# A change to a kernel

A Trainium2 kernel in Tile for eight cores. Each change is traced through the code before it is run; then its result is given, and at the end why.

## The inputs

From the reference program:

~~~python
D_MODEL = 1024
BATCH = 1
SEQ = 512
DEPTH = 1
HEAD_DIM = 64
D_MIX = D_MODEL
NSA_WIDTH = D_MIX // 2
NSA_HEADS = NSA_WIDTH // HEAD_DIM
NSA_KV_HEADS = 2
NSA_GQA = NSA_HEADS // NSA_KV_HEADS
KV_WIDTH = NSA_KV_HEADS * HEAD_DIM
CMP_BLOCK = 32
CMP_STRIDE = 16
CMP_HIDDEN = 2 * HEAD_DIM
SEL_BLOCK = 64
SEL_TOPK = 16
WINDOW = 512
Q_BLOCK = 64
N_BRANCH = 3
RWKV_WIDTH = D_MIX - NSA_WIDTH
RWKV_HEADS = RWKV_WIDTH // HEAD_DIM
DECAY_LORA = 64
AAA_LORA = 64
GATE_LORA = 128
D_FF = 4 * D_MODEL
RMS_EPS = 1e-6
GN_EPS = HEAD_DIM * 1e-5
NEG_BIG = -1e30
FORCED_SCORE = 1e6
NSA_SIZES = (NSA_WIDTH,) + (KV_WIDTH,) * 6 + (NSA_HEADS * N_BRANCH,)
RWKV_SIZES = (RWKV_WIDTH,) * 3 + (DECAY_LORA, AAA_LORA, GATE_LORA)
NSA_COLS = sum(NSA_SIZES)
RWKV_COLS = sum(RWKV_SIZES)
D_IN_PROJ = NSA_COLS + RWKV_COLS
kernel_name = 'hybrid_nsa_rwkv7_layer'
_first_inputs = setup_float32
_narrow_inputs = setup_float32
~~~

The reference program's inputs, by name, type and shape, before any split over the cores:

~~~text
x: bfloat16 [1, 512, 1024]
ln_mix_g: bfloat16 [1, 1024]
w_in: bfloat16 [1, 1024, 3096]
nsa_gate_b: bfloat16 [1, 24]
q_norm_g: bfloat16 [1, 64]
kc_norm_g: bfloat16 [1, 64]
ks_norm_g: bfloat16 [1, 64]
kw_norm_g: bfloat16 [1, 64]
cmp_k_pos: bfloat16 [1, 32, 64]
cmp_k_w1: bfloat16 [1, 2048, 128]
cmp_k_w2: bfloat16 [1, 128, 64]
cmp_v_pos: bfloat16 [1, 32, 64]
cmp_v_w1: bfloat16 [1, 2048, 128]
cmp_v_w2: bfloat16 [1, 128, 64]
rwkv_mu: bfloat16 [1, 1792]
rwkv_w0: bfloat16 [1, 512]
rwkv_w2: bfloat16 [1, 64, 512]
rwkv_a0: bfloat16 [1, 512]
rwkv_a2: bfloat16 [1, 64, 512]
rwkv_g2: bfloat16 [1, 128, 512]
rwkv_k_k: bfloat16 [1, 512]
rwkv_k_a: bfloat16 [1, 512]
rwkv_r_k: bfloat16 [1, 8, 64]
rwkv_lnx_w: bfloat16 [1, 512]
rwkv_lnx_b: bfloat16 [1, 512]
w_out: bfloat16 [1, 1024, 1024]
ln_ffn_g: bfloat16 [1, 1024]
w_ff1: bfloat16 [1, 1024, 4096]
w_ff2: bfloat16 [1, 4096, 1024]
~~~

## The kernel

This version passes the check below. Parts that the changes do not touch are left out, as marked.

~~~python
import numpy as np
import ml_dtypes
import concourse.bass as bass
from concourse import mybir
F32 = mybir.dt.float32
BF = mybir.dt.bfloat16
AF = mybir.ActivationFunctionType
OP = mybir.AluOpType
AX = mybir.AxisListType
T = 512
D = 1024
C1 = -0.5 * float(np.exp(-0.5))
NEG = -1.0e30
EIGHT = ("core_a", "core_b", "hbm")
def input_shard_spec():
    return {
        "nsa_gate_b": (None, EIGHT),
        "rwkv_w0": (None, EIGHT),
        "rwkv_a0": (None, EIGHT),
        "rwkv_w2": (None, None, EIGHT),
        "rwkv_a2": (None, None, EIGHT),
        "rwkv_g2": (None, None, EIGHT),
# ... lines 23 to 32 left out
    ident = np.eye(128)
# ... lines 34 to 53 left out
    full = np.zeros((8, 128, 512 + 128), np.float32)
# ... lines 55 to 59 left out
def kernel(tc, ins, outs):
# ... lines 61 to 75 left out
    ):
        def bank(tag, bufs, dt=F32, p=128, f=512):
            return ps.tile([p, f], dt, name=tag, tag=tag, bufs=bufs)
        def mm(**kw):
            return bank("mm", 4, **kw)
        def cb(**kw):
            return bank("cb", 4, **kw)
        cst = keep.tile([128, 1152], BF, name="cst")
        tab = keep.tile([128, 640], F32, name="tab")
        valid = keep.tile([128, 4, 32], BF, name="valid")
        ident = cst[:, 0:128]
# ... lines 87 to 93 left out
        wo = keep.tile([128, 8, 1024], BF, name="wo")
        f1 = keep.tile([128, 8, 2048], BF, name="f1")
        f2 = keep.tile([128, 16, 1024], BF, name="f2")
        xres = keep.tile([128, 1024], BF, name="xres")
        mine = keep.tile([128, 4, 2, 128], BF, name="mine")
        va = keep.tile([128, 8], F32, name="va")
        vec = keep.tile([128, 46], F32, name="vec")
        eps = keep.tile([128, 4], F32, name="eps")
        zer = keep.tile([128, 128], BF, name="zer")
        nc.gpsimd.memset(zer[:], 0.0)
        onesb = keep.tile([128, 4], BF, name="onesb")
        nc.gpsimd.memset(onesb[:], 1.0)
        onesf = keep.tile([128, 64], F32, name="onesf")
# ... lines 107 to 113 left out
        warm = sb.tile([128, 512], BF, name="warm", tag="sqy")
        nc.gpsimd.memset(warm[:], 0.5)
        xt_ = [pr.tile([128, 1024], BF, name="x", tag="x", bufs=4) for _ in range(4)]
        xd = ins["x"][0].rearrange("(t p) d -> p t d", p=128)
        gbc = pr.tile([128, 1024], BF, name="gbc")
        wi = ins["w_in"][0].rearrange("(k p) c -> p k c", p=128)
        w_lo = pr.tile([128, 8, 128], BF, name="w_lo")
        w_xg = pr.tile([128, 8, 128], BF, name="w_xg")
        w_kq = pr.tile([128, 8, 2, 64], BF, name="w_kq")
        w_vr = pr.tile([128, 8, 2, 64], BF, name="w_vr")
        w_ks = sb.tile([128, 8, 2, 64], BF, name="w_ks")
        w_kv = sb.tile([128, 8, 2, 64], BF, name="w_kv")
        w_tm = sb.tile([128, 8, 131], BF, name="w_tm")
        R0 = 1304
        ra = pr.tile([8, 128], BF, name="ra")
        rb_ = sb.tile([46, 128], BF, name="rb")
# ... lines 130 to 152 left out
        w2d = sb.tile([128, 2, 64], BF, name="w2d")
        nc.gpsimd.dma_start(out=w2d[0:64, 0, :], in_=ins["rwkv_w2"][0])
        nc.gpsimd.dma_start(out=w2d[64:128, 0, :], in_=ins["rwkv_a2"][0])
        g2 = sb.tile([128, 64], BF, name="g2")
# ... lines 157 to 162 left out
        cw1 = sb.tile([128, 2, 16, 128], BF, name="cw1")
        cw2 = sb.tile([128, 2, 64], BF, name="cw2")
        for j, kv in enumerate("kv"):
            dma(out=cw1[:, j], in_=ins[f"cmp_{kv}_w1"][0].rearrange("(a p) c -> p a c", p=128))
            dma(out=cw2[:, j], in_=ins[f"cmp_{kv}_w2"][0])
        dma(out=tab[:], in_=tab_d[bass.ds(pid, 1), :, :].rearrange("a p c -> (a p) c"))
        dma(out=valid[:], in_=val_d[:, :].rearrange("p (t n) -> p t n", t=4))
        gb = sb.tile([128, 3], BF, name="gb")
        dma(out=gb[:], in_=ins["nsa_gate_b"][0:1, :].broadcast_to([128, 3]))
        dma(out=wo[0:64], in_=ins["w_out"][0, 0:512].rearrange("(r p) c -> p r c", p=64))
        dma(out=wo[64:128], in_=ins["w_out"][0, 512:1024].rearrange("(r p) c -> p r c", p=64))
# ... lines 174 to 180 left out
        ss = sb.tile([128, 4], F32, name="ss")
        rsd = sb.tile([128, 4], F32, name="rsd")
        xT = sb.tile([128, 8, 512], BF, name="xT")
        junk = pr.tile([128, 1024], BF, name="junk", bufs=1)
        ENG = mybir.EngineType
        b13 = []
        def proj_tiles2(p, parts, toks):
            for o, ws in parts:
                for t in toks:
                    i = t % 2
                    for k in range(8):
                        for p0, w in ws:
                            m = w.shape[-1]
                            nc.tensor.matmul(p[p0 : p0 + m, o + i * 128 : o + i * 128 + 128], lhsT=w[:, k, :], rhs=xT[:, k, t * 128 : t * 128 + 128], start=(k == 0), stop=(k == 7))
        def proj13(hf, toks):
            proj_tiles2(b13[hf], ((0, [(0, w_lo)]), (256, [(0, w_kq[:].rearrange("p k a c -> p k (a c)"))])), toks)
        region = tc.manual_schedule(engines={ENG.PE, ENG.Activation, ENG.DVE, ENG.Pool})
        region.__enter__()
# ... lines 199 to 206 left out
        nc.gpsimd.tensor_copy(w2d[:, 1, :], w2d[:, 0, :])
        b13.append(mm())
        b13.append(mm())
        for t in range(4):
            pt = cb(dt=BF, f=1024)
            for k in range(8):
                nc.tensor.transpose(pt[:, k * 128 : k * 128 + 128], xt_[t][:, k * 128 : k * 128 + 128], ident)
            if t < 2:
                for _ in range(2):
                    nc.tensor.matmul(pwm[:], lhsT=xt_[t][:, 0:128], rhs=xt_[t][:, 0:512], start=True, stop=True)
            ptv = pt[:].rearrange("p (k c) -> p k c", k=8)
            if t == 3:
                nc.vector.tensor_copy(xT[:, :, t * 128 : t * 128 + 128], ptv)
            else:
                nc.scalar.copy(xT[:, :, t * 128 : t * 128 + 128], ptv)
            if t == 2:
                proj13(0, (0,))
        pv = cb(dt=BF, f=64)
        nc.tensor.transpose(pv[:, 0:8], ra[:], ident[0:8, 0:8])
        nc.vector.tensor_copy(va[:], pv[:, 0:8])
        omu = keep.tile([128, 4], F32, name="omu")
        nc.vector.tensor_scalar(out=omu[:], in0=va[:, 0:4], scalar1=-1.0, scalar2=1.0, op0=OP.mult, op1=OP.add)
        gs = keep.tile([128, 4], F32, name="gs")
# ... lines 230 to 232 left out
        hb = keep.tile([128, 2], F32, name="hb")
# ... lines 234 to 238 left out
        def rdma(**kw):
            i1 = nc.gpsimd.dma_start(**kw)
            tc.add_manual_dep(i1.ins, last_pow.ins.name, nosync(), reason="after the norms")
# ... lines 242 to 251 left out
        for nm, pool in (("z3", pr), ("z4", pr), ("z1", sb), ("z2", sb)):
            zs[nm] = pool.tile([128, 512], F32, name=nm)
        bnd = pr.tile([128, 4], F32, name="bnd")
        def shift_mix(p, n0, n, rows, j, nm, prev=None):
            z = zs[nm][rows]
            nc.scalar.activation(z[:, n0 : n0 + n], p, AF.Identity, scale=omu[rows, j : j + 1])
            nc.vector.scalar_tensor_tensor(out=z[:, n0 + 1 : n0 + n], in0=p[:, 0 : n - 1], scalar=va[rows, j : j + 1], in1=z[:, n0 + 1 : n0 + n], op0=OP.mult, op1=OP.add)
            if prev is not None:
                nc.vector.scalar_tensor_tensor(out=z[:, n0 : n0 + 1], in0=prev, scalar=va[rows, j : j + 1], in1=z[:, n0 : n0 + 1], op0=OP.mult, op1=OP.add)
            return z[:, n0 : n0 + n]
        f32t = lambda nm, p=128, pool=pr: pool.tile([p, 512], F32, name=nm)
        lo = pr.tile([128, 512], BF, name="lo")
        thw, tha, e2, ea = (f32t(n) for n in ("thw", "tha", "e2", "ea"))
        gf, tg_ = tha, zs["z4"]
        sg = sb.tile([128, 512], BF, name="sg")
        ones = pr.tile([128, 256], F32, name="ones")
        nc.gpsimd.memset(ones[:], 1.0)
        Ls = pr.tile([128, 513], F32, name="Ls")
        nc.gpsimd.memset(Ls[:, 0:1], 0.0)
        wst = sb.tile([64, 4], F32, name="wst")
        sqk = pr.tile([128, 512], BF, name="sqk")
        ssk = pr.tile([128, 4], F32, name="ssk")
        rsk = pr.tile([128, 4], F32, name="rsk")
        bk = sb.tile([128, 4, 128], BF, name="bk")
        ar = sb.tile([128, 4, 2, 128], BF, name="ar")
        vb = pr.tile([128, 512], BF, name="vb")
        vt = sb.tile([128, 4, 64], BF, name="vt")
        bkt = sb.tile([128, 4, 128], BF, name="bkt")
        tanhs = []
        c4 = lambda ap: ap.rearrange("p (c t) -> p c t", t=128)
        def window(ap, n):
            return bass.AP(tensor=ap.tensor, offset=ap.offset, ap=[list(ap.ap[0]), [128, 2], [1, n]])
        d1 = pr.tile([128, 4, 129], F32, name="d1")
        qf = sb.tile([128, 512], F32, name="qf")
        def head_a(hf):
            s = 256 * hf
            hs = slice(s, s + 256)
            cs = slice(2 * hf, 2 * hf + 2)
            pb_ = b13[hf]
            if hf == 0:
                nc.vector.tensor_copy(bnd[:, 0:1], pb_[:, 255:256])
                nc.vector.tensor_copy(bnd[0:64, 1:2], pb_[0:64, 511:512])
            z3 = shift_mix(pb_[:, 0:256], s, 256, slice(0, 128), 2, "z3", bnd[:, 0:1] if hf else None)
            tanhs.append(nc.scalar.activation(lo[0:64, hs], z3[0:64], AF.Tanh))
            nc.vector.tensor_copy(lo[64:128, hs], z3[64:128])
            z1 = shift_mix(pb_[0:64, 256:512], s, 256, slice(0, 64), 0, "z1", bnd[0:64, 1:2] if hf else None)
            nc.scalar.activation(sqk[0:64, hs], z1, AF.Square, scale=va[0:64, 4:5])
            nc.gpsimd.tensor_copy(zs["z1"][64:128, hs], z1)
            pwa, pab = cb(), cb()
            nc.tensor.matmul(pwa[:, 0:256], lhsT=w2d[0:64].rearrange("p a c -> p (a c)"), rhs=lo[0:64, hs], start=True, stop=True)
            nc.tensor.matmul(pab[:, 0:256], lhsT=w2d[64:128].rearrange("p a c -> p (a c)"), rhs=lo[64:128, hs], start=True, stop=True)
            tanhs.append(nc.scalar.activation(thw[:, hs], pwa[:, 0:256], AF.Tanh, scale=0.5, bias=hb[:, 0:1]))
            tanhs.append(nc.scalar.activation(tha[:, hs], pab[:, 0:256], AF.Tanh, scale=0.5, bias=hb[:, 1:2]))
            nc.scalar.copy(qf[64:128, hs], pb_[64:128, 256:512])
        def head_a2(hf):
            s = 256 * hf
            cs = slice(2 * hf, 2 * hf + 2)
            psk = cb()
            for i in range(2):
                nc.tensor.matmul(psk[:, i : i + 1], lhsT=sqk[0:64, s + i * 128 : s + i * 128 + 128], rhs=pairones[0:64, 0:1], start=True, stop=True)
            nc.vector.tensor_scalar(out=ssk[:, cs], in0=psk[:, 0:2], scalar1=1e-24, scalar2=None, op0=OP.max)
            nc.gpsimd.tensor_tensor(out=rsk[:, cs], in0=ssk[:, cs], in1=eps[:, 2:4], op=OP.pow)
        prks = {}
        def head_b1(hf):
            s = 256 * hf
            hs = slice(s, s + 256)
            cs = slice(2 * hf, 2 * hf + 2)
            z1 = zs["z1"][:, hs]
            dg = pr.tile([128, 2, 128], F32, name="dg", bufs=2)
            nc.vector.tensor_scalar(out=dg[:, 0, :], in0=ident, scalar1=rsk[:, 2 * hf : 2 * hf + 1], scalar2=None, op0=OP.mult)
            nc.scalar.activation(dg[:, 1, :], ident, AF.Identity, scale=rsk[:, 2 * hf + 1 : 2 * hf + 2])
            prk = cb()
            nc.tensor.matmul(prk[0:64, 0:256], lhsT=onesf[:], rhs=dg[:].rearrange("p a t -> p (a t)"), start=True, stop=True)
            prks[hf] = prk
        def head_b2(hf):
            s = 256 * hf
            hs = slice(s, s + 256)
            cs = slice(2 * hf, 2 * hf + 2)
            z1 = zs["z1"][:, hs]
            prk = prks[hf]
            nc.vector.tensor_tensor_scan(out=Ls[:, 1 + s : 257 + s], data0=thw[:, hs], data1=ones[:], initial=Ls[:, s : s + 1] if hf else 0.0, op0=OP.add, op1=OP.add)
            mid = c4(Ls[:, 1 + s : 257 + s])[:, :, 63:64]
            nc.vector.tensor_tensor(out=d1[:, cs, :], in0=window(Ls[:, s : s + 257], 129), in1=mid.broadcast_to([128, 2, 129]), op=OP.subtract)
            nc.scalar.activation(e2[:, hs], d1[:, cs, 1:129], AF.Exp, scale=-C1)
            nc.scalar.activation(ea[0:64, hs], d1[0:64, cs, 0:128], AF.Exp, scale=C1)
            nc.scalar.activation(ea[64:128, hs], d1[64:128, cs, 1:129], AF.Exp, scale=C1)
            nc.gpsimd.tensor_scalar(out=gf[:, hs], in0=tha[:, hs], scalar1=gs[:, 0:1], scalar2=gs[:, 1:2], op0=OP.mult, op1=OP.add)
            nc.vector.tensor_tensor(out=gf[:, hs], in0=gf[:, hs], in1=e2[:, hs], op=OP.mult)
            nc.vector.scalar_tensor_tensor(out=z1[0:64], in0=z1[0:64], scalar=va[0:64, 4:5], in1=prk[0:64, 0:256], op0=OP.mult, op1=OP.mult)
            nc.vector.tensor_tensor(out=bk[:, cs], in0=c4(z1), in1=c4(gf[:, hs]), op=OP.mult)
            nc.vector.scalar_tensor_tensor(out=ar[0:64, cs, 0, :], in0=c4(z1[0:64]), scalar=-1.0, in1=c4(ea[0:64, hs]), op0=OP.mult, op1=OP.mult)
            nc.vector.tensor_copy(ar[64:128, cs, 0, :], ar[0:64, cs, 0, :])
        def r_part(hf):
            s = 256 * hf
            hs = slice(s, s + 256)
            cs = slice(2 * hf, 2 * hf + 2)
            z2 = zs["z2"][:, hs]
            nc.vector.tensor_tensor(out=ar[64:128, cs, 1, :], in0=c4(z2[64:128]), in1=c4(ea[64:128, hs]), op=OP.mult)
            nc.scalar.copy(ar[0:64, cs, 1, :], ar[64:128, cs, 1, :])
        i64 = ident[0:64, 0:64]
        v2 = lambda ap: ap.rearrange("p (c a) -> p c a", c=2)
        def evac(dst, src, eng):
            if eng == 0:
                nc.vector.tensor_copy(dst, src)
            else:
                nc.scalar.copy(dst, src)
        class H:
            pass
        hv = [H(), H()]
        def tl(name, *shape):
            tag = {"ee20": "q40", "ee21": "q41", "ee40": "q80", "ee41": "q81", "ee0": "q20", "ee1": "q21", "xa10": "s10", "xa11": "s11", "xa20": "s20", "xa21": "s21", "xa30": "s30", "xa31": "s31"}.get(name, name)
            return md.tile([128, *shape], BF, name=name, tag=tag)
        sqn = {"q2": 0, "q4": 1, "q8": 0, "ee2": 0, "ee4": 1}
        def squares(h, src, name, want=(0, 1)):
            dst = tl(name + str(h.i), 2, 2, 128)
            p = cb()
            for i in range(2):
                for a in want:
                    nc.tensor.matmul(p[:, i * 256 + a * 128 : i * 256 + a * 128 + 128], lhsT=src(i, 1 - a), rhs=src(i, a), start=True, stop=True)
            pv_ = p[:].rearrange("p (c a t) -> p c a t", c=2, a=2)
            if len(want) == 2:
                evac(dst[:], pv_, (sqn[name] + h.i + 1) % 2)
            else:
                evac(dst[:, :, want[0], :], pv_[:, :, want[0], :], (sqn[name] + h.i + 1) % 2)
            return dst
        def apply(h, lhs, rhs, name, add=True):
            dst = tl(name + str(h.i), 2, 128)
            p = cb()
            for i in range(2):
                o = p[:, i * 128 : i * 128 + 128]
                nc.tensor.matmul(o, lhsT=lhs(i), rhs=rhs[:, i], start=True, stop=True)
            pv_ = p[:, 0:256].rearrange("p (c t) -> p c t", c=2)
            if add:
                nc.vector.tensor_tensor(out=dst[:], in0=pv_, in1=rhs[:], op=OP.add)
            else:
                nc.vector.tensor_copy(dst[:], pv_)
            return dst
        def s_pre(h):
            pt = cb()
            for i in range(2):
                c = 2 * h.i + i
                nc.tensor.matmul(pt[:, 128 + i * 128 : 256 + i * 128], lhsT=bk[:, c, :], rhs=ident, start=True, stop=True)
                nc.tensor.matmul(pt[:, i * 64 : i * 64 + 64], lhsT=vb[0:64, c * 128 : c * 128 + 128], rhs=center[0:64, 0:64], start=True, stop=True)
            cs = slice(2 * h.i, 2 * h.i + 2)
            nc.scalar.copy(vt[:, cs], v2(pt[:, 0:128]))
            nc.scalar.copy(bkt[:, cs], v2(pt[:, 128:384]))
        def s_mats(h):
            h.dd, h.oo, h.ak, h.rk, h.rb = (tl(n + str(h.i), 2, k * 128) for n, k in (("dd", 2), ("oo", 1), ("ak", 1), ("rk", 1), ("rb", 1)))
            pA = cb()
            for i in range(2):
                c = 2 * h.i + i
                nc.tensor.matmul(pA[:, i * 128 : i * 128 + 128], lhsT=bk[0:64, c], rhs=ar[0:64, c, 0], start=True, stop=True)
                nc.tensor.matmul(pA[:, 256 + i * 128 : 384 + i * 128], lhsT=ar[0:64, c, 0], rhs=bk[0:64, c], start=True, stop=True)
            nc.vector.tensor_tensor(out=h.dd[:].rearrange("p a (c t) -> p a c t", c=2), in0=pA[:].rearrange("p (a c t) -> p a c t", a=2, c=2), in1=m_dd.rearrange("p (a t) -> p a t", a=2).unsqueeze(2).broadcast_to([128, 2, 2, 128]), op=OP.mult)
            nc.scalar.copy(h.oo[:], v2(pA[:, 256:512]))
            nc.gpsimd.tensor_tensor(out=h.oo[:], in0=h.oo[:], in1=m_off.unsqueeze(1).broadcast_to([128, 2, 128]), op=OP.mult)
        def s_mats2(h):
            pB, pC = cb(), cb()
            for i in range(2):
                c = 2 * h.i + i
                nc.tensor.matmul(pB[:, i * 256 : i * 256 + 256], lhsT=bk[64:128, c], rhs=ar[64:128, c].rearrange("p a t -> p (a t)"), start=True, stop=True)
                nc.tensor.matmul(pC[:, i * 128 : i * 128 + 128], lhsT=bk[0:64, c], rhs=ar[0:64, c, 1], start=True, stop=True)
            raw = md.tile([128, 3, 2, 128], BF, name="raw", bufs=1)
            nc.scalar.copy(raw[:, 0:2], pB[:].rearrange("p (c a t) -> p a c t", c=2, a=2))
            nc.scalar.copy(raw[:, 2], v2(pC[:, 0:256]))
            bc = lambda m: m.unsqueeze(1).broadcast_to([128, 2, 128])
            nc.gpsimd.tensor_tensor(out=h.ak[:], in0=raw[:, 0], in1=bc(m_us), op=OP.mult)
            nc.gpsimd.tensor_tensor(out=h.rb[:], in0=raw[:, 2], in1=bc(m_ui), op=OP.mult)
            nc.gpsimd.tensor_tensor(out=h.rk[:], in0=raw[:, 1], in1=bc(m_ui), op=OP.mult)
        def s_q2(h):
            h.q2 = squares(h, lambda i, a: h.dd[:, 1 - a, i * 128 : i * 128 + 128], "q2")
            h.s1 = tl("s1" + str(h.i), 2, 128)
            nc.gpsimd.tensor_tensor(out=h.s1[:], in0=v2(h.dd[:, 0]), in1=ident.unsqueeze(1).broadcast_to([128, 2, 128]), op=OP.add)
        def s_xr(h):
            h.xr = tl("xr" + str(h.i), 2, 128)
            p = cb()
            for i in range(2):
                c = 2 * h.i + i
                nc.tensor.matmul(p[:, i * 128 : i * 128 + 64], lhsT=ar[0:64, c, 0], rhs=i64, start=True, stop=True)
                nc.tensor.matmul(p[:, i * 128 + 64 : i * 128 + 128], lhsT=h.ak[:, i], rhs=vt[:, c], start=True, stop=True)
            nc.scalar.copy(h.xr[:], v2(p[:, 0:256]))
        def s_q4(h):
            h.q4 = squares(h, lambda i, a: h.q2[:, i, a], "q4")
            h.s2 = apply(h, lambda i: h.q2[:, i, 0], h.s1, "s2")
        def s_q8(h):
            h.q8 = squares(h, lambda i, a: h.q4[:, i, a], "q8", want=(0,))
            h.s3 = apply(h, lambda i: h.q4[:, i, 0], h.s2, "s3")
        def s_s4(h):
            h.s4 = apply(h, lambda i: h.q8[:, i, 0], h.s3, "s4")
        def s_ee(h):
            h.ee = tl("ee" + str(h.i), 2, 2, 128)
            p = cb()
            for i in range(2):
                nc.tensor.matmul(p[:, i * 256 : i * 256 + 128], lhsT=h.s4[:, i], rhs=h.oo[:, i], start=True, stop=True)
                nc.tensor.matmul(p[:, i * 256 + 128 : i * 256 + 256], lhsT=h.oo[:, i], rhs=h.s4[:, i], start=True, stop=True)
            evac(h.ee[:], p[:].rearrange("p (c a t) -> p c a t", c=2, a=2), h.i)
            h.x1 = apply(h, lambda i: h.s4[:, i], h.xr, "xa1", add=False)
        def s_ee2(h):
            h.ee2 = squares(h, lambda i, a: h.ee[:, i, a], "ee2")
            h.x2 = apply(h, lambda i: h.ee[:, i, 1], h.x1, "xa2")
        def s_ee4(h):
            h.ee4 = squares(h, lambda i, a: h.ee2[:, i, a], "ee4", want=(1,))
            h.x3 = apply(h, lambda i: h.ee2[:, i, 1], h.x2, "xa3")
        def s_xf(h):
            h.xf = apply(h, lambda i: h.ee4[:, i, 1], h.x3, "xa4")
        qt = md.tile([64, 4, 128], BF, name="qt")
        hw = md.tile([64, 3, 64], F32, name="hw")
        gt = md.tile([64, 2, 64], BF, name="gt")
        ms = md.tile([64, 4, 64], BF, name="ms")
        def s_state(h):
            cset = (0, 1) if h.i == 0 else (2,)
            pG = cb()
            for n_, c in enumerate(cset):
                i = c - 2 * h.i
                o = pG[0:64, n_ * 64 : n_ * 64 + 64]
                nc.tensor.matmul(o, lhsT=bkt[:, c, 0:64], rhs=h.xf[:, i, 64:128], start=True, stop=False)
                nc.tensor.matmul(o, lhsT=bkt[:, c, 64:128], rhs=vt[:, c], start=False, stop=True)
                if c > 0:
                    o = pG[0:64, 128:192]
                    nc.tensor.matmul(o, lhsT=h.xf[:, i, 0:64], rhs=bkt[:, c, 0:64], start=True, stop=False)
                    nc.tensor.matmul(o, lhsT=i64, rhs=i64, start=False, stop=True)
            nc.scalar.copy(gt[:, h.i], pG[0:64, 128:192])
            n = len(cset)
            c0 = cset[0]
            nc.vector.tensor_tensor(out=hw[:, c0 : c0 + n], in0=pG[0:64, 0 : n * 64].rearrange("p (c v) -> p c v", c=n), in1=wst[:, c0 : c0 + n].unsqueeze(2).broadcast_to([64, n, 64]), op=OP.mult)
            if h.i == 0:
                nc.vector.tensor_copy(ms[:, 1], hw[:, 0])
            pQ = cb()
            for i in range(2):
                c = 2 * h.i + i
                o = pQ[0:64, i * 128 : i * 128 + 128]
                nc.tensor.matmul(o, lhsT=h.xf[:, i, 0:64], rhs=h.rb[:, i], start=True, stop=False)
                nc.tensor.matmul(o, lhsT=i64, rhs=ar[0:64, c, 1], start=False, stop=True)
            nc.scalar.copy(qt[:, 2 * h.i : 2 * h.i + 2], v2(pQ[0:64, 0:256]))
        def s_state2(h):
            c = 1 + h.i
            pm = cb()
            nc.tensor.matmul(pm[0:64, 0:64], lhsT=gt[:, c - 1], rhs=ms[:, c], start=True, stop=True)
            nc.vector.scalar_tensor_tensor(out=ms[:, c + 1], in0=pm[0:64, 0:64], scalar=wst[:, c : c + 1], in1=hw[:, c], op0=OP.mult, op1=OP.add)
        gg = md.tile([64, 512], F32, name="gg", tag="w_ks")
        gw = md.tile([64, 512], F32, name="gw", tag="gbc")
        rk = md.tile([128, 512], BF, name="rk", tag="vb")
        bv = md.tile([64, 512], F32, name="bv", tag="e2")
        sqy = md.tile([128, 512], BF, name="sqy", tag="sqy")
        rsy = md.tile([64, 512], F32, name="rsy", tag="junk")
        z2 = zs["z2"]
        def s_gate():
            pg = cb()
            nc.tensor.matmul(pg[0:64, :], lhsT=g2[:], rhs=sg[:], start=True, stop=True)
            nc.scalar.copy(gg[:], pg[0:64, :])
            nc.gpsimd.tensor_tensor(out=c4(rk[64:128]), in0=ar[64:128, :, 1, :], in1=bk[64:128], op=OP.mult)
            pb = cb()
            nc.tensor.matmul(pb[0:64, :], lhsT=rkm[64:128], rhs=rk[64:128], start=True, stop=True)
            nc.vector.tensor_tensor(out=bv[:], in0=pb[0:64, :], in1=z2[0:64], op=OP.mult)
            nc.gpsimd.tensor_scalar(out=bv[:], in0=bv[:], scalar1=vec[0:64, 1:2], scalar2=None, op0=OP.add)
            nc.gpsimd.tensor_tensor(out=bv[:], in0=bv[:], in1=gg[:], op=OP.mult)
            nc.gpsimd.tensor_scalar(out=gw[:], in0=gg[:], scalar1=vec[0:64, 0:1], scalar2=None, op0=OP.mult)
        def s_out(h):
            hs = slice(256 * h.i, 256 * h.i + 256)
            cs = slice(2 * h.i, 2 * h.i + 2)
            pY = cb()
            for i in range(2):
                c = 2 * h.i + i
                o = pY[0:64, i * 128 : i * 128 + 128]
                nc.tensor.matmul(o, lhsT=vt[:, c], rhs=h.rk[:, i], start=True, stop=False)
                nc.tensor.matmul(o, lhsT=h.xf[:, i, 64:128], rhs=h.rb[:, i], start=False, stop=(c == 0))
                if c > 0:
                    nc.tensor.matmul(o, lhsT=ms[:, c], rhs=qt[:, c], start=False, stop=True)
            nc.scalar.activation(sqy[0:64, hs], pY[0:64, 0:256], AF.Square)
            nc.vector.tensor_tensor(out=gw[:, hs], in0=pY[0:64, 0:256], in1=gw[:, hs], op=OP.mult)
        def s_out2(h):
            hs = slice(256 * h.i, 256 * h.i + 256)
            cs = slice(2 * h.i, 2 * h.i + 2)
            pvr = cb()
            nc.tensor.matmul(pvr[0:64, 0:256], lhsT=pairmean[0:64, 0:64], rhs=sqy[0:64, hs], start=True, stop=True)
            rsqrt_into(rsy[:, hs], pvr[0:64, 0:256], eps[0:64, 1:2])
            nc.vector.tensor_tensor(out=rsy[:, hs], in0=rsy[:, hs], in1=gw[:, hs], op=OP.mult)
            nc.vector.tensor_tensor(out=mine[64:128, cs, 0, :], in0=c4(rsy[:, hs]), in1=c4(bv[:, hs]), op=OP.add)
            nc.vector.tensor_copy(mine[64:128, cs, 1, :], mine[64:128, cs, 0, :])
        hv[0].i, hv[1].i = 0, 1
        h0, h1 = hv
        wv = lambda w: w[:].rearrange("p k a c -> p k (a c)")
        fillers = []
        def fill(n):
            for _ in range(n):
                if fillers:
                    fillers.pop(0)()
        def drain_to(mark):
            while mark not in done and fillers:
                fillers.pop(0)()
        done = set()
        late = {}
        def rsqrt_into(dst, src, bias, scale=1.0):
            i1 = nc.scalar.activation(dst, src, AF.Ln, scale=scale, bias=bias)
            tc.add_manual_dep(i1.ins, pre.ins.name, nosync(), reason="table order")
            nc.scalar.activation(dst, dst, AF.Exp, scale=-0.5)
        def add_project(w, after, mark):
            box = []
            def step(k):
                if k == 0:
                    box.append(mm())
                p = box[0]
                nc.tensor.matmul(p[:], lhsT=w[:, k, :], rhs=xT[:, k, :], start=(k == 0), stop=(k == 7))
                if k == 7:
                    late[mark] = lambda: after(p)
                    done.add(mark)
            fillers.extend((lambda k=k: step(k)) for k in range(8))
        kf = sb.tile([128, 512], F32, name="kf", tag="z3")
        kcs = md.tile([128, 2, 8, 34], BF, name="kcs")
        vsw = sb.tile([128, 4, 128], BF, name="vsw")
        gl = sb.tile([128, 4, 3], F32, name="gl")
        def after_ks(p):
            nc.scalar.copy(kf[:], p[:])
        def after_vr(p):
            shift_mix(p[:], 0, 512, slice(0, 128), 1, "z2")
            nc.gpsimd.tensor_copy(vb[0:64, :], zs["z2"][0:64])
        def after_kv(p):
            for j in range(2):
                src = p[64 * j : 64 * j + 64].rearrange("p (n a u) -> p u a n", a=8, u=2)
                nc.scalar.copy(kcs[0:64, j, :, 1:33], src[:, 0])
                nc.vector.tensor_copy(kcs[64:128, j, :, 1:33], src[:, 1])
        def after_xg(p):
            shift_mix(p[:], 0, 512, slice(0, 128), 3, "z4")
            z4 = zs["z4"]
            nc.vector.tensor_scalar(out=z4[:], in0=z4[:], scalar1=-1.0, scalar2=80.0, op0=OP.mult, op1=OP.min)
            nc.scalar.activation(z4[:], z4[:], AF.Exp)
            nc.scalar.activation(z4[:], z4[:], AF.Ln, bias=1.0)
            nc.scalar.activation(sg[:], z4[:], AF.Exp, scale=-1.0)
        def add_values():
            box = {}
            def step(t, k0):
                if t % 2 == 0 and k0 == 0:
                    box[t // 2] = mm()
                p = box[t // 2]
                o = p[:, (t % 2) * 131 : (t % 2) * 131 + 131]
                for k in (k0, k0 + 1):
                    nc.tensor.matmul(o, lhsT=xT[:, k, t * 128 : t * 128 + 128], rhs=w_tm[:, k, :], start=(k == 0), stop=(k == 7))
                if t % 2 and k0 == 6:
                    pv_ = p[:, 0:262].rearrange("p (t n) -> p t n", t=2)
                    ts_ = slice(t - 1, t + 1)
                    nc.scalar.copy(vsw[:, ts_], pv_[:, :, 0:128])
                    nc.vector.tensor_tensor(out=gl[:, ts_], in0=pv_[:, :, 128:131], in1=gb[:].unsqueeze(1).broadcast_to([128, 2, 3]), op=OP.add)
                    if t == 3:
                        nc.vector.tensor_scalar(out=gl[:], in0=gl[:], scalar1=-40.0, scalar2=None, op0=OP.max)
                        nc.scalar.activation(gl[:], gl[:], AF.Exp, scale=-1.0)
                        nc.vector.tensor_scalar(out=gl[:], in0=gl[:], scalar1=1.0, scalar2=None, op0=OP.add)
            fillers.extend((lambda t=t, k=k: step(t, k)) for t in range(4) for k in range(0, 8, 2))
        nrm = {}
        def norm_sq(p, rows, name):
            sq = sb.tile([128, 512], BF, name=name + "_sq", tag={"qn": "lo", "kn": "kn_sq"}[name])
            nc.gpsimd.tensor_tensor(out=sq[rows], in0=p[rows], in1=p[rows], op=OP.mult)
            nrm[name] = sq
        def head_norm(p, rows, gvec, name):
            sq = nrm[name]
            pm_ = mm()
            nc.tensor.matmul(pm_[rows], lhsT=pairmean[rows, rows], rhs=sq[rows], start=True, stop=True)
            rs = sb.tile([128, 512], F32, name=name + "_rs", tag={"qn": "w_kq", "kn": "w_lo"}[name])
            rsqrt_into(rs[rows], pm_[rows], eps[rows, 0:1])
            o = sb.tile([128, 512], BF, name=name)
            nc.vector.scalar_tensor_tensor(out=o[rows], in0=p[rows], scalar=gvec[rows], in1=rs[rows], op0=OP.mult, op1=OP.mult)
            return o
        pe_region = tc.manual_schedule(engines={ENG.PE})
        pe_region.__enter__()
        upper, full = slice(64, 128), slice(0, 128)
        head_a(0)
        add_project(wv(w_ks), after_ks, "ks")
        fill(4)
        head_a2(0)
        fill(2)
        head_a(1)
        fill(2)
        head_b1(0)
        head_b2(0)
        add_project(wv(w_vr), after_vr, "vr")
        fill(4)
        head_a2(1)
        pre = nc.scalar.preload_act_table_set("natural_log_exp_and_others")
        for ti in tanhs:
            tc.add_manual_dep(pre.ins, ti.ins.name, nosync(), reason="table order")
        late["ks"]()
        norm_sq(qf, upper, "qn")
        fill(4)
        s_mats(h0)
        add_values()
        fill(2)
        head_b1(1)
        head_b2(1)
        fill(2)
        s_q2(h0)
        late["vr"]()
        fill(2)
        pv = mm(dt=BF, f=64)
        nc.tensor.transpose(pv[:, 0:46], rb_[:], ident[0:46, 0:46])
        nc.scalar.copy(vec[:], pv[:, 0:46])
        pv4 = vec[:, 14:46].rearrange("p (j u a) -> p u j a", j=2, u=2)
        nc.gpsimd.tensor_copy(kcs[:, :, :, 0], pv4[:, 0])
        nc.gpsimd.tensor_copy(kcs[:, :, :, 33], pv4[:, 1])
        gq = keep.tile([128, 1], F32, name="gq")
        nc.gpsimd.tensor_scalar(out=gq[:], in0=vec[:, 3:4], scalar1=0.125, scalar2=None, op0=OP.mult)
        rkm = keep.tile([128, 64], BF, name="rkm")
        nc.gpsimd.tensor_copy(rkm[:], vec[:, 2:3].broadcast_to([128, 64]))
        s_mats(h1)
        r_part(0)
        norm_sq(kf, full, "kn")
        r_part(1)
        fill(2)
        s_q4(h0)
        fill(2)
        s_q2(h1)
        fill(2)
        qn = head_norm(qf, upper, gq[:, 0:1], "qn")
        nc.scalar.copy(qn[0:64], qn[64:128])
        s_pre(h0)
        s_q8(h0)
        fill(2)
        kn = head_norm(kf, full, vec[:, 4:5], "kn")
        s_q4(h1)
        s_mats2(h0)
        fill(2)
        s_s4(h0)
        add_project(wv(w_kv), after_kv, "kv")
        add_project(w_xg[:], after_xg, "xg")
        fill(2)
        hy = md.tile([128, 2, 31], F32, name="hy")
        hh = md.tile([128, 2, 31], BF, name="hh")
        vcm = md.tile([32, 64], BF, name="vcm")
        sqc = md.tile([64, 31], BF, name="sqc")
        rsc = md.tile([64, 31], F32, name="rsc")
        kcn = md.tile([64, 32], BF, name="kcn")
        hx = md.tile([128, 2, 31], F32, name="hx")
        hb2 = md.tile([128, 2], F32, name="hb2")
        cbx = {}
        def add_compress():
            def step(j, a0):
                if j == 0 and a0 == 0:
                    cbx["ph"] = mm()
                    nc.tensor.matmul(cbx["ph"][:, 0:66], lhsT=zer[:], rhs=cst[:, 0:66], start=True, stop=False)
                ph = cbx["ph"]
                for a in range(a0, a0 + 4):
                    u = 0 if a < 8 else 1
                    nc.tensor.matmul(ph[:, j * 33 + u : j * 33 + u + 32], lhsT=cw1[:, j, a, :], rhs=kcs[:, j, a % 8, 2 * u : 2 * u + 32], start=False, stop=(j == 1 and a == 15))
            fillers.extend((lambda j=j, a=a: step(j, a)) for j in range(2) for a in range(0, 16, 4))
        def compress_gelu():
            ph = cbx["ph"]
            phv = ph[:, 0:66].rearrange("p (j n) -> p j n", j=2)
            nc.scalar.copy(hb2[:], phv[:, :, 0])
            nc.vector.tensor_tensor(out=hb2[:], in0=phv[:, :, 32], in1=hb2[:], op=OP.add)
            nc.vector.tensor_tensor(out=hx[:], in0=phv[:, :, 1:32], in1=hb2[:].unsqueeze(2).broadcast_to([128, 2, 31]), op=OP.add)
            nc.vector.tensor_tensor(out=hy[:], in0=hx[:], in1=hx[:], op=OP.mult)
            nc.vector.tensor_scalar(out=hy[:], in0=hy[:], scalar1=0.044715, scalar2=1.0, op0=OP.mult, op1=OP.add)
            nc.vector.scalar_tensor_tensor(out=hy[:], in0=hy[:], scalar=-2.0 * float(np.sqrt(2.0 / np.pi)), in1=hx[:], op0=OP.mult, op1=OP.mult)
            nc.vector.tensor_scalar(out=hy[:], in0=hy[:], scalar1=60.0, scalar2=None, op0=OP.min)
            nc.scalar.activation(hy[:], hy[:], AF.Exp)
            nc.vector.tensor_scalar(out=hy[:], in0=hy[:], scalar1=1.0, scalar2=None, op0=OP.add)
            nc.vector.reciprocal(hy[:], hy[:])
            nc.vector.tensor_tensor(out=hh[:], in0=hx[:], in1=hy[:], op=OP.mult)
        def compress_b():
            ph = cbx["ph"]
            pk, pk2 = ph[:, 128:256], ph[:, 256:320]
            nc.tensor.matmul(pk[0:64, 0:31], lhsT=cw2[:, 0], rhs=hh[:, 0], start=True, stop=True)
            nc.tensor.matmul(pk[0:31, 64:128], lhsT=hh[:, 1], rhs=cw2[:, 1], start=True, stop=True)
            nc.scalar.copy(vcm[0:31], pk[0:31, 64:128])
            nc.scalar.activation(sqc[:], pk[0:64, 0:31], AF.Square)
        def compress_c():
            ph = cbx["ph"]
            pk, pk2 = ph[:, 128:256], ph[:, 256:320]
            nc.tensor.matmul(pk2[0:64, 0:31], lhsT=pairmean[0:64, 0:64], rhs=sqc[:], start=True, stop=True)
            rsqrt_into(rsc[:], pk2[0:64, 0:31], eps[0:64, 0:1])
            nc.gpsimd.memset(kcn[:], 0.0)
            nc.vector.scalar_tensor_tensor(out=kcn[:, 0:31], in0=pk[0:64, 0:31], scalar=vec[0:64, 5:6], in1=rsc[:], op0=OP.mult, op1=OP.mult)
        den = md.tile([128, 4, 3], F32, name="den")
        wg = md.tile([128, 4, 3], F32, name="wg")
# ... lines 724 to 726 left out
        def unit_a(t, b):
            n = 128 * (t + 1)
            h0 = b * 64
            pS = mm()
            nc.tensor.matmul(pS[:, 0:n], lhsT=qn[h0 : h0 + 64, t * 128 : t * 128 + 128], rhs=kn[h0 : h0 + 64, 0:n], start=True, stop=True)
            sS = md.tile([128, 512], F32, name="sS", tag="x", bufs=4)
            nm = md.tile([128, 1], F32, name="nm", bufs=4)
            nc.vector.tensor_tensor_reduce(out=sS[:, 0:n], in0=pS[:, 0:n], in1=tab[:, 512 - n : 512], scale=-1.0, scalar=3.0e38, op0=OP.add, op1=OP.min, accum_out=nm[:])
            pe = md.tile([128, 512], BF, name="pe", bufs=4)
            wc = wg[:, t, b + 1 : b + 2]
            nc.scalar.activation(pe[:, 0:n], sS[:, 0:n], AF.Exp, scale=-1.0, bias=nm[:], accum_out=den[:, t, b + 1 : b + 2])
            nc.vector.tensor_tensor(out=wc, in0=den[:, t, b + 1 : b + 2], in1=gl[:, t, b + 1 : b + 2], op=OP.mult)
            nc.vector.reciprocal(wc, wc)
            nc.vector.tensor_scalar(out=pe[:, 0:n], in0=pe[:, 0:n], scalar1=wc, scalar2=None, op0=OP.mult)
            pes[(t, b)] = pe
        def unit_b(t, b):
            pe = pes[(t, b)]
            n = 128 * (t + 1)
            h0 = b * 64
            pT = cb(dt=BF, f=1024)
            for j in range(t + 1):
                nc.tensor.transpose(pT[:, j * 128 : j * 128 + 128], pe[:, j * 128 : j * 128 + 128], ident)
            pTs = md.tile([128, 512], BF, name="pTs", bufs=2)
            evac(pTs[:, 0:n], pT[:, 0:n], 1 - b)
            for j in range(t + 1):
                nc.tensor.matmul(pO[0:64, t * 128 : t * 128 + 128], lhsT=vsw[:, j, h0 : h0 + 64], rhs=pTs[:, j * 128 : j * 128 + 128], start=False, stop=False)
        def cmp_attn():
            psc = cb()
            for t in range(4):
                nc.tensor.matmul(psc[:, t * 32 : t * 32 + 32], lhsT=qn[0:64, t * 128 : t * 128 + 128], rhs=kcn[:], start=True, stop=True)
            sc = md.tile([128, 4, 32], F32, name="sc")
            nc.vector.tensor_tensor(out=sc[:], in0=psc[:, 0:128].rearrange("p (t n) -> p t n", t=4), in1=tab[:, 512:640].rearrange("p (t n) -> p t n", t=4), op=OP.add)
            mx = md.tile([128, 4], F32, name="mx")
            nc.vector.tensor_reduce(out=mx[:], in_=sc[:], axis=AX.X, op=OP.max)
            nc.vector.tensor_tensor(out=sc[:], in0=sc[:], in1=mx[:].unsqueeze(2).broadcast_to([128, 4, 32]), op=OP.subtract)
            nc.scalar.activation(sc[:], sc[:], AF.Exp)
            nc.vector.tensor_reduce(out=den[:, :, 0], in_=sc[:, :, 0:31], axis=AX.X, op=OP.add)
            nc.vector.tensor_tensor(out=wg[:, :, 0], in0=den[:, :, 0], in1=gl[:, :, 0], op=OP.mult)
            nc.vector.reciprocal(wg[:, :, 0], wg[:, :, 0])
            nc.vector.tensor_tensor(out=sc[:], in0=sc[:], in1=valid[:], op=OP.mult)
            pc = md.tile([128, 4, 32], BF, name="pc")
            nc.vector.tensor_tensor(out=pc[:], in0=sc[:], in1=wg[:, :, 0:1].broadcast_to([128, 4, 32]), op=OP.mult)
            cbx["pc"] = pc
        def cmp_attn2():
            pc = cbx["pc"]
            pct = cb(dt=BF, f=1024)
            for t in range(4):
                nc.tensor.transpose(pct[0:32, t * 128 : t * 128 + 128], pc[:, t, :], ident)
            pcs = md.tile([128, 512], BF, name="pcs", tag="sqk")
            nc.scalar.copy(pcs[0:32], pct[0:32, 0:512])
            cbx["pcs"] = pcs
        def cmp_attn3():
            pcs = cbx["pcs"]
            for t in range(4):
                nc.tensor.matmul(pO[0:64, t * 128 : t * 128 + 128], lhsT=vcm[0:31], rhs=pcs[0:31, t * 128 : t * 128 + 128], start=False, stop=(t == 3))
        U = [(3, 0), (3, 1), (2, 0), (2, 1), (1, 0), (1, 1), (0, 0), (0, 1)]
        pipe = [("a", 0), ("a", 1), ("a", 2), ("b", 0), ("a", 3), ("b", 1), ("a", 4), ("b", 2), ("a", 5), ("b", 3), ("a", 6), ("b", 4), ("a", 7), ("b", 5), ("b", 6), ("b", 7)]
        def att(n=1):
            for _ in range(n):
                if pipe:
                    k, u = pipe.pop(0)
                    (unit_a if k == "a" else unit_b)(*U[u])
        s_q8(h1)
        s_pre(h1)
        fill(2)
        s_xr(h0)
        s_ee(h0)
        att()
        fill(2)
        s_s4(h1)
        s_mats2(h1)
        fill(2)
        late["kv"]()
        add_compress()
        s_ee2(h0)
        att()
        fill(2)
        s_xr(h1)
        s_ee(h1)
        fill(2)
        att()
        s_ee4(h0)
        fill(2)
        s_ee2(h1)
        drain_to("xg")
        late["xg"]()
        att()
        s_xf(h0)
        fill(2)
        att()
        for c in range(3):
            a, b = Ls[0:64, c * 128 + 64 : c * 128 + 65], Ls[0:64, c * 128 + 192 : c * 128 + 193]
            nc.vector.tensor_tensor(out=wst[:, c : c + 1], in0=b, in1=a, op=OP.subtract)
        nc.scalar.activation(wst[:, 0:3], wst[:, 0:3], AF.Exp, scale=C1)
        s_ee4(h1)
        fill(2)
        att()
        s_state(h0)
        fill(2)
        att()
        s_xf(h1)
        s_state2(h0)
        drain_to("never")
        compress_gelu()
        att()
        s_state(h1)
        s_gate()
        att()
        s_out(h0)
        compress_b()
        att()
        s_state2(h1)
        att()
        s_out2(h0)
        compress_c()
        att()
        s_out(h1)
        att()
        cmp_attn()
        att()
        s_out2(h1)
        att()
        cmp_attn2()
        att(9)
        cmp_attn3()
        pe_region.__exit__(None, None, None)
        nc.scalar.copy(mine[0:64, :, 0, :], c4(pO[0:64, :]))
        nc.vector.tensor_copy(mine[0:64, :, 1, :], c4(pO[0:64, :]))
        front_cm.__exit__(None, None, None)
        with tc.sbuf_pool(name="late", bufs=1, reuse_waits="tile") as lt:
            yr = lt.tile([128, 8, 128], BF, name="yr")
            with tc.collective(replica_groups=G8, shared_outs=[yr[:]], sems=1) as cc:
                (recv,) = cc.sems
                n = cc.remote_dma_broadcast_einops(yr[:], mine[:].rearrange("p a b t -> p (a b) t"), remote_sem=recv, rearrange="R p S f -> S p R f")
                cc.wait_inc(recv, n, acquire=[yr[:]])
            x1t = lt.tile([128, 8, 128], BF, name="x1t")
            x1b = lt.tile([128, 8, 128], BF, name="x1b")
            sqx = lt.tile([128, 8, 128], BF, name="sqx")
            x1h = lt.tile([128, 1024], F32, name="x1h")
            sx = lt.tile([128, 4], F32, name="sx")
            for h in range(2):
                p = mm()
                for m in range(4):
                    ms_ = slice((4 * h + m) * 128, (4 * h + m) * 128 + 128)
                    o = p[:, m * 128 : m * 128 + 128]
                    for r in range(8):
                        nc.tensor.matmul(o, lhsT=wo[:, r, ms_], rhs=yr[:, r, :], start=(r == 0), stop=False)
                    nc.tensor.matmul(o, lhsT=xres[:, ms_], rhs=ident, start=False, stop=True)
                m4 = slice(4 * h, 4 * h + 4)
                nc.vector.tensor_tensor(out=x1t[:, m4], in0=c4(p[:]), in1=vec[:, 6 + 4 * h : 10 + 4 * h].unsqueeze(2).broadcast_to([128, 4, 128]), op=OP.mult)
                nc.scalar.copy(x1b[:, m4], c4(p[:]))
                nc.scalar.activation(sqx[:, m4], c4(p[:]), AF.Square)
            hid = lt.tile([128, 16, 128], BF, name="hid")
            for m4 in range(4):
# ... lines 881 to 885 left out
                rl = lt.tile([128, 512], F32, name="rl", bufs=2)
                nc.scalar.activation(rl[:], p[:], AF.Relu)
                nc.vector.tensor_tensor(out=hid[:, m4 * 4 : m4 * 4 + 4, :], in0=c4(rl[:]), in1=c4(p[:]), op=OP.mult)
                if m4 == 0:
                    pt = cb(dt=BF, f=1024)
                    for k in range(8):
                        nc.tensor.transpose(pt[:, k * 128 : k * 128 + 128], x1b[:, k, :], ident)
                    nc.scalar.mul(x1h[:], pt[:], 0.5)
                    pss = cb()
# ... lines 895 to 898 left out
            NP, W = 4, 256
            part = lt.tile([128, NP, W], BF, name="part")
            every = lt.tile([128, NP, 8, W], BF, name="every")
            fin = lt.tile([128, NP, 4, W], BF, name="fin")
# ... lines 903 to 917 left out
~~~

## The check

Each version is built for the chip and then run in the instruction-level simulator with its race detector on. The run must end, and the outputs must be finite and agree with the reference within bounds. A version can fail by a data race, a semaphore race, a deadlock, NaN or inf, wrong values, a read of memory that it has not written, or a refusal by the build. The simulator fills memory that was never written with NaN and refuses most reads of bytes that still belong to an earlier tile. Tile gives a tile its slot at its first write; tiles of one tag take their slots in the order in which the code first writes them, while other ready work may be reordered; a deadlock over slots is found when the kernel is built. The race detector takes semaphore waits and drains, with what follows from them, as order. Queue order serves between TensorE's matmuls and transposes, except in the row-tile case below; on another engine it does not order a compute instruction's write after an earlier compute instruction's read, whatever the distance. It also counts as data races, when nothing orders them, two engines on one PSUM bank and 32-partition quadrant, reads included; two matmuls from different row tiles of one tiling mode into one bank and quadrant; and two Pool instructions in which different Q7 cores both read or both write the same 16 partitions, the cores being counted from each operand's start partition. A wait on an engine's compute instruction covers its earlier compute instructions. Most reads of SBUF or PSUM bytes last written under another tensor's name are refused, padding included.

## Change 1, to the kernel above

~~~diff
--- before.py
+++ after.py
@@ -302,7 +302,6 @@
             nc.tensor.matmul(pab[:, 0:256], lhsT=w2d[64:128].rearrange("p a c -> p (a c)"), rhs=lo[64:128, hs], start=True, stop=True)
             tanhs.append(nc.scalar.activation(thw[:, hs], pwa[:, 0:256], AF.Tanh, scale=0.5, bias=hb[:, 0:1]))
             tanhs.append(nc.scalar.activation(tha[:, hs], pab[:, 0:256], AF.Tanh, scale=0.5, bias=hb[:, 1:2]))
-            nc.scalar.copy(qf[64:128, hs], pb_[64:128, 256:512])
         def head_a2(hf):
             s = 256 * hf
             cs = slice(2 * hf, 2 * hf + 2)
@@ -318,8 +317,7 @@
             cs = slice(2 * hf, 2 * hf + 2)
             z1 = zs["z1"][:, hs]
             dg = pr.tile([128, 2, 128], F32, name="dg", bufs=2)
-            nc.vector.tensor_scalar(out=dg[:, 0, :], in0=ident, scalar1=rsk[:, 2 * hf : 2 * hf + 1], scalar2=None, op0=OP.mult)
-            nc.scalar.activation(dg[:, 1, :], ident, AF.Identity, scale=rsk[:, 2 * hf + 1 : 2 * hf + 2])
+            nc.vector.tensor_tensor(out=dg[:], in0=ident.unsqueeze(1).broadcast_to([128, 2, 128]), in1=rsk[:, cs].unsqueeze(2).broadcast_to([128, 2, 128]), op=OP.mult)
             prk = cb()
             nc.tensor.matmul(prk[0:64, 0:256], lhsT=onesf[:], rhs=dg[:].rearrange("p a t -> p (a t)"), start=True, stop=True)
             prks[hf] = prk
@@ -615,30 +613,34 @@
         upper, full = slice(64, 128), slice(0, 128)
         head_a(0)
         add_project(wv(w_ks), after_ks, "ks")
+        add_project(wv(w_vr), after_vr, "vr")
+        add_values()
+        add_project(wv(w_kv), after_kv, "kv")
+        add_project(w_xg[:], after_xg, "xg")
         fill(4)
         head_a2(0)
         fill(2)
         head_a(1)
-        fill(2)
+        fill(3)
         head_b1(0)
         head_b2(0)
-        add_project(wv(w_vr), after_vr, "vr")
-        fill(4)
+        fill(2)
         head_a2(1)
         pre = nc.scalar.preload_act_table_set("natural_log_exp_and_others")
         for ti in tanhs:
             tc.add_manual_dep(pre.ins, ti.ins.name, nosync(), reason="table order")
-        late["ks"]()
-        norm_sq(qf, upper, "qn")
-        fill(4)
-        s_mats(h0)
-        add_values()
-        fill(2)
+        fill(5)
         head_b1(1)
         head_b2(1)
-        fill(2)
+        late["ks"]()
+        for hf in range(2):
+            nc.scalar.copy(qf[64:128, 256 * hf : 256 * hf + 256], b13[hf][64:128, 256:512])
+        s_mats(h0)
+        norm_sq(kf, full, "kn")
+        norm_sq(qf, upper, "qn")
+        late["vr"]()
+        fill(4)
         s_q2(h0)
-        late["vr"]()
         fill(2)
         pv = mm(dt=BF, f=64)
         nc.tensor.transpose(pv[:, 0:46], rb_[:], ident[0:46, 0:46])
@@ -651,27 +653,23 @@
         rkm = keep.tile([128, 64], BF, name="rkm")
         nc.gpsimd.tensor_copy(rkm[:], vec[:, 2:3].broadcast_to([128, 64]))
         s_mats(h1)
+        fill(2)
+        kn = head_norm(kf, full, vec[:, 4:5], "kn")
         r_part(0)
-        norm_sq(kf, full, "kn")
         r_part(1)
-        fill(2)
         s_q4(h0)
         fill(2)
         s_q2(h1)
-        fill(2)
         qn = head_norm(qf, upper, gq[:, 0:1], "qn")
-        nc.scalar.copy(qn[0:64], qn[64:128])
+        nc.gpsimd.tensor_copy(qn[0:64], qn[64:128])
+        fill(2)
         s_pre(h0)
         s_q8(h0)
         fill(2)
-        kn = head_norm(kf, full, vec[:, 4:5], "kn")
         s_q4(h1)
+        fill(2)
         s_mats2(h0)
-        fill(2)
         s_s4(h0)
-        add_project(wv(w_kv), after_kv, "kv")
-        add_project(w_xg[:], after_xg, "xg")
-        fill(2)
         hy = md.tile([128, 2, 31], F32, name="hy")
         hh = md.tile([128, 2, 31], BF, name="hh")
         vcm = md.tile([32, 64], BF, name="vcm")
@@ -787,63 +785,63 @@
                     k, u = pipe.pop(0)
                     (unit_a if k == "a" else unit_b)(*U[u])
         s_q8(h1)
+        att()
+        fill(2)
         s_pre(h1)
-        fill(2)
         s_xr(h0)
         s_ee(h0)
         att()
         fill(2)
         s_s4(h1)
+        att()
+        late["kv"]() if "kv" in late else None
+        fill(2)
         s_mats2(h1)
-        fill(2)
-        late["kv"]()
-        add_compress()
         s_ee2(h0)
         att()
         fill(2)
         s_xr(h1)
         s_ee(h1)
-        fill(2)
-        att()
+        att()
+        fill(2)
         s_ee4(h0)
-        fill(2)
-        s_ee2(h1)
+        att()
         drain_to("xg")
         late["xg"]()
-        att()
+        add_compress()
+        s_ee2(h1)
+        att()
+        fill(2)
         s_xf(h0)
-        fill(2)
-        att()
+        att()
+        fill(2)
         for c in range(3):
             a, b = Ls[0:64, c * 128 + 64 : c * 128 + 65], Ls[0:64, c * 128 + 192 : c * 128 + 193]
             nc.vector.tensor_tensor(out=wst[:, c : c + 1], in0=b, in1=a, op=OP.subtract)
         nc.scalar.activation(wst[:, 0:3], wst[:, 0:3], AF.Exp, scale=C1)
         s_ee4(h1)
-        fill(2)
-        att()
+        att()
+        fill(2)
         s_state(h0)
-        fill(2)
-        att()
+        att()
+        fill(2)
         s_xf(h1)
         s_state2(h0)
-        drain_to("never")
         compress_gelu()
         att()
         s_state(h1)
+        att()
         s_gate()
+        compress_b()
         att()
         s_out(h0)
-        compress_b()
-        att()
         s_state2(h1)
         att()
+        compress_c()
         s_out2(h0)
-        compress_c()
-        att()
         s_out(h1)
         att()
         cmp_attn()
-        att()
         s_out2(h1)
         att()
         cmp_attn2()
~~~

### Trace

1. Hunks in diff order.
- `head_a`: the scalar copy of `b13[hf][64:128, 256:512]` into `qf` leaves.
- `head_b1`: two writes of `dg` become one broadcast `tensor_tensor` over `ident` and `rsk[:, cs]`.
- After `head_a(0)`: all five projections queue at once (ks, vr, values, kv, xg). Fill counts change, `qf` is copied after `head_b2(1)`, and `norm_sq` and `late["vr"]` move.
- Next hunk: `kn` is normed earlier, the `qn` half copy goes to Pool, and the later kv and xg queueing goes.
- Last hunk: `att` and `fill` are reordered, the kv call becomes `late["kv"]() if "kv" in late else None`, `add_compress()` moves behind `late["xg"]()`, and `drain_to("never")` goes.
- Touched: the `mm` ring of 4 banks, `qf`, `dg`, `kf`, `kcs`, `gl`, `qn`.

2. The moved `qf` copy. Does it read what it did before? Both halves of `b13` were completed by `proj13` calls; one is printed, the others are in lines left out. The copy keeps the same rows 64:128 and columns 256:512, and the loop over `hf` in 0, 1 covers `qf` columns 0:256 and 256:512. `norm_sq(qf, upper, "qn")` comes after it in the code and reads rows 64:128 only. The bytes are written under the name `qf` first, so this closes.

3. The longer life of the `b13` banks. Can the ring of four `mm` banks lock? The printed tiles in first-write order are b13[0], b13[1], ks, vr. The fifth is `box[0]` of `add_values`, first written at filler 17. It follows the two `qf` copies and `late["vr"]` in the code, and those copies need only finished matmuls. The later `pv` and `head_norm` banks come after `after_ks` and `after_vr` have been issued as readers. No reader of an old bank depends on a newer bank here, so no cycle shows.

4. The new `dg` write. Out is [128, 2, 128] F32. `ident.unsqueeze(1).broadcast_to` has that shape, and `rsk[:, cs]` is [128, 2] broadcast to it. All three start at partition 0 in SBUF, so both inputs share a start quadrant, as the Trainium skill's VectorE page asks. Plane a is the identity times `rsk` column `2*hf + a`, the same values as before. Legal and equal.

5. Is each `late` entry present when it is called? The queue holds 8 ks, 8 vr, 16 values (four `t` by four `k`), 8 kv and 8 xg: fillers 1-8, 9-16, 17-32, 33-40 and 41-48. Running totals are:
- fill(4) 4; fill(2) 6 after `head_a2(0)`; fill(3) 9 after `head_a(1)`; fill(2) 11 after `head_b2(0)`; fill(5) 16.
- `late["ks"]()` and `late["vr"]()` both come at 16, so both marks exist.
- fill(4) 20; fill(2) 22 after `s_q2(h0)`; fill(2) 24 after `s_mats(h1)`; 26 after `s_q4(h0)`; 28 after the `qn` copy; 30 after `s_q8(h0)`; 32 after `s_q4(h1)`.

`add_values` ends exactly at 32, so `gl` and `vsw` have their writers before the first `unit_a`.

6. The same count into the last hunk. After `s_q8(h1)` and one `att()`, fill(2) gives 34. After `s_ee(h0)` and `att()`, fill(2) gives 36. Then come `s_s4(h1)`, `att()` and the line `late["kv"]() if "kv" in late else None`. At 36, kv has run steps k = 0 to 3 only. `late[mark] = lambda: after(p)` runs under `if k == 7`, which is filler 40. So `"kv" in late` is false and the expression yields None.

7. Is `after_kv` called anywhere later? Fillers go on: 38 after that line, 40 after `s_ee2(h0)`, where the mark is set. Then 42 after `s_ee(h1)`, and `drain_to("xg")` takes the rest to 48. The only call after it is `late["xg"]()`. `drain_to` pops fillers and calls nothing in `late`. In the printed code `after_kv` has no other caller, so it is traced zero times.

8. Who then writes `kcs`? The tile is [128, 2, 8, 34]. The remaining writers are `nc.gpsimd.tensor_copy(kcs[:, :, :, 0], pv4[:, 0])` and the same for index 33. Indices 1 to 32 were written only in `after_kv`, through `kcs[0:64, j, :, 1:33]` and `kcs[64:128, j, :, 1:33]`. They now have no writer under that name.

9. Does something read them? `add_compress()` queues 2 times 4 = 8 steps with `rhs=kcs[:, j, a % 8, 2 * u : 2 * u + 32]`. At a = 0, u = 0 the columns are 0 to 31, of which 1 to 31 are unwritten. At a = 8, u = 1 they are 2 to 33, of which 2 to 32 are unwritten. The first trip, j = 0, a = 0, already reads unwritten bytes.

10. Do those 8 steps run, now that `drain_to("never")` is gone? After `add_compress()` the fills are 2 after `s_ee2(h1)`, 2 after `s_xf(h0)`, 2 after `s_ee4(h1)` and 2 after `s_state(h0)`: 8 in all, before `compress_gelu()`. The last trip, j = 1, a = 12 to 15, closes the group. The lost drain is therefore harmless, and the faulty reads occur on every schedule.

11. The `qn` half copy on Pool. Two Q7 cores could meet on the same partitions. The instruction reads 64:128 and writes 0:64. Its source comes from a DVE write, which the tile dependency covers. PSUM is not involved, so the rule that Pool cannot touch PSUM holds.

12. The attention pipe. Sixteen single `att()` calls precede `att(9)`, against 16 pipe entries, so all run. `pe` has `bufs=4`; the order a0, a1, a2, b0, a3, b1 keeps at most three live. No slot cycle follows. The initialisation of `pO` lies in lines left out, which this diff does not alter.

13. The kv bank without a reader. Its last accessor is the matmul at filler 40, so its release needs no evacuation. The omission therefore need not show as a deadlock.

14. Weighing. The ring, `dg` and `qf` changes close, and the Pool change likely does. The certain fault is the skipped `after_kv`: 36 fillers run where 40 are needed, and the compression matmuls then read `kcs` columns 1 to 32 that nothing wrote. NaN in the compressed keys would be the consequence, but the unwritten read itself comes first. The forecast is a failure on the read of unwritten `kcs` bytes in the first compression step.

Verdict before the run: it reads memory that it has not written, or goes out of bounds (chance of passing: 3 in 100).

### Result

The version read memory that it had not written, or went out of bounds.

~~~text
concourse.bass_interp.WorkerFailure: Worker process crashed during simulation: 1 (exit code 1), 2 (exit code 1), 3 (exit code 1), 4 (exit code 1), 5 (exit code 1), 6 (exit code 1), 7 (exit code 1), 8 (exit code 1)
Worker 1 raised RuntimeError: Attempt to read data for sbuf tensor kcs_402 (id: 82) accessed memory that's partially uninitialized
(The other workers' errors are in this exception's `raised`, and on stderr.)
~~~

## Trying a fix

Steps 6 to 10 found this fault: the message's `kcs_402`, "partially uninitialized" on worker 1, is the tile whose columns 1 to 32 lost `after_kv`. The repair calls it after the fill reaching filler 40, ahead of xg's bank at filler 41, rather than after `drain_to("xg")`.

~~~diff
--- before.py
+++ after.py
@@ -795,5 +795,4 @@
         s_s4(h1)
         att()
-        late["kv"]() if "kv" in late else None
         fill(2)
         s_mats2(h1)
@@ -801,4 +800,5 @@
         att()
         fill(2)
+        late["kv"]()
         s_xr(h1)
         s_ee(h1)
~~~

At filler 40 the kv mark exists, so the unconditional call finds its entry. `after_kv` writes columns 1:33 in both halves before `add_compress()` queues a reader, and Pool fills 0 and 33. The kv bank gains readers that need only its finished matmuls, so the four-bank ring should not lock. The eight compression steps still finish before `compress_gelu()`. The remaining risk is a race in the reordered attention and compression code that the crash hid. Chance of passing: 86 in 100.

The patched version passed the check.

The run confirms that `kcs` is now written before the compression steps and that no slot deadlock or race shows in the rest of the change; it was not run on a chip. The patch cures the fault and adds no order beyond the missing data flow. It gives up only the earlier place of the kv call; the fill counts stay. A call between `drain_to("xg")` and `add_compress()` would also follow filler 40.

## Why change 1 failed

The rule, that bytes must be written before being read, comes from the check. Before the change these lines were protected by an unconditional `late["kv"]()`: a missing entry would have stopped tracing instead of skipping the evacuation. A chip would be harmed: the code never moves the kv projection into `kcs`, so the compressed branch would work on stale bytes (not run).

The trace in hindsight. The trace reached the real cause. Steps 5 and 6 decided it, and their running fill totals recount as given. Steps 7 to 10 hold. The failing run reached the simulator, so the build found no slot deadlock there, and the patched version passed with the kv bank read as well, which bears on steps 3 and 13. Step 2 on the other `proj13` calls and step 12 on the start of `pO` rested on left-out lines, neither deciding.

To carry over. When a change reorders a queue of trace-time callbacks and makes a call conditional on an entry in a dictionary, count the queue steps run before that line and check that the call still happens before its buffer is read.
